# A change to a kernel

A Trainium2 kernel in Tile for eight cores. Each change is traced through the code before it is run; then its result is given, and at the end why.

## The inputs

From the reference program:

~~~python
D_MODEL = 1024
BATCH = 1
SEQ = 256
DEPTH = 1
CHUNK = 64
Q_BLOCK = 128
POOL_WINDOWS = (2, 4, 8, 16)
N_POOL_GROUPS = len(POOL_WINDOWS)
POOL_WIDTH = D_MODEL // 2
POOL_GROUP = POOL_WIDTH // N_POOL_GROUPS
N_HEADS = 4
HEAD_DIM = D_MODEL // 16
V_HEAD_DIM = 2 * HEAD_DIM
QK_WIDTH = N_HEADS * 2 * HEAD_DIM
ATTN_WIDTH = N_HEADS * V_HEAD_DIM
ROT_DIM = HEAD_DIM // 4
ROPE_THETA = 500000.0
N_BRANCHES = 2
IN_WIDTH = POOL_WIDTH + 2 * QK_WIDTH + ATTN_WIDTH + N_BRANCHES * D_MODEL
N_EXPERTS = 32
TOP_K = 4
D_EXPERT = D_MODEL
SWIGLU_LIMIT = 7.0
SWIGLU_ALPHA = 1.702
NORM_EPS = 1e-6
kernel_name = "hybrid_pool_diffattn_moe_block"
_drawn_inputs = setup_float32
def setup_float32(seed: int = 0) -> dict:
    key = jax.random.key(0)
    ks = jax.random.split(key, 26)
    f32 = jnp.float32
    nrm = lambda k, shape, sc: jax.random.normal(k, shape, f32) * sc
    L, D, E, F = DEPTH, D_MODEL, N_EXPERTS, D_EXPERT
    return {
        "x": nrm(ks[0], (BATCH, SEQ, D), 1.0),
        "mix_norm_g": 1.0 + nrm(ks[1], (L, D), 0.05),
        "w_in": nrm(ks[2], (L, D, IN_WIDTH), D ** -0.5),
        "b_branch_gate": nrm(ks[3], (L, N_BRANCHES * D), 0.02),
        "pool_w": nrm(ks[4], (L, N_POOL_GROUPS, POOL_GROUP, POOL_GROUP), POOL_GROUP ** -0.5),
        "pool_scale": 1.0 + nrm(ks[5], (L, POOL_WIDTH), 0.1),
        "pool_up": nrm(ks[6], (L, POOL_WIDTH, D), POOL_WIDTH ** -0.5),
        "q_norm_g": 1.0 + nrm(ks[7], (L, HEAD_DIM), 0.05),
        "k_norm_g": 1.0 + nrm(ks[8], (L, HEAD_DIM), 0.05),
        "lambda_q1": nrm(ks[9], (L, HEAD_DIM), 0.1),
        "lambda_k1": nrm(ks[10], (L, HEAD_DIM), 0.1),
        "lambda_q2": nrm(ks[11], (L, HEAD_DIM), 0.1),
        "lambda_k2": nrm(ks[12], (L, HEAD_DIM), 0.1),
        "subln_g": 1.0 + nrm(ks[13], (L, V_HEAD_DIM), 0.05),
        "attn_up": nrm(ks[14], (L, ATTN_WIDTH, D), ATTN_WIDTH ** -0.5),
        "w_out": nrm(ks[15], (L, D, D), D ** -0.5),
        "ffn_norm_g": 1.0 + nrm(ks[16], (L, D), 0.05),
        "router_w": nrm(ks[17], (L, D, E), D ** -0.5),
        "router_b": nrm(ks[18], (L, E), 0.01),
        "exp_w_gate": nrm(ks[19], (L, E, D, F), D ** -0.5),
        "exp_b_gate": nrm(ks[20], (L, E, F), 0.02),
        "exp_w_up": nrm(ks[21], (L, E, D, F), D ** -0.5),
        "exp_b_up": nrm(ks[22], (L, E, F), 0.02),
        "exp_w_down": nrm(ks[23], (L, E, F, D), F ** -0.5),
        "exp_b_down": nrm(ks[24], (L, E, D), 0.02),
    }
def setup_float32(seed=0):
    import zlib
    import numpy as np
    out = dict(_drawn_inputs(seed))
    spreads = {}
    factors = {'b_branch_gate': 3.16,
     'lambda_k1': 5.419,
     'exp_b_gate': 7.054,
     'exp_b_up': 8.0,
     'exp_b_down': 6.691}
    for name, (base, spread) in spreads.items():
        noise = np.random.default_rng([zlib.crc32(name.encode()), seed]).standard_normal(out[name].shape)
        drawn = base * np.exp(spread * noise) if base else spread * noise
        out[name] = __import__('jax').numpy.asarray(drawn.astype(out[name].dtype))
    for name, factor in factors.items():
        out[name] = (out[name] * factor).astype(out[name].dtype)
    return out
def setup_inputs():
    return {k: jnp.asarray(v).astype(jnp.bfloat16) for k, v in setup_float32(0).items()}
~~~

## The kernel

This version passes the check below.

~~~python
import numpy as np
import ml_dtypes
import concourse.bass as bass
from concourse import mybir
BF = mybir.dt.bfloat16
F32 = mybir.dt.float32
ALU = mybir.AluOpType
ACTF = mybir.ActivationFunctionType
AX = mybir.AxisListType
ALL8 = ("core_a", "core_b", "hbm")
NE = 4
CAP = 64
THR = 64
EPS = 1e-6
DEPTH = 1 << 20
BLOCKS = ((0, 512), (512, 768), (768, 1024))
def input_shard_spec():
    return {
        "w_out": (None, ALL8, None),
        "pool_up": (None, None, ALL8),
        "attn_up": (None, None, ALL8),
        "exp_w_gate": (None, ALL8, None, None),
        "exp_b_gate": (None, ALL8, None),
        "exp_w_up": (None, ALL8, None, None),
        "exp_b_up": (None, ALL8, None),
        "exp_w_down": (None, ALL8, None, None),
        "exp_b_down": (None, ALL8, None),
    }
def _tables():
    bf = ml_dtypes.bfloat16
    core = np.zeros((8, 128, 352), np.float32)
    tok = np.arange(256)
    for c in range(8):
        half = c % 2
        own = half * 128 + np.arange(128)
        w = (2, 4, 8, 16)[c // 2]
        d = own[None, :] - tok[:, None]
        a = ((d >= 0) & (d < w)) / np.minimum(own[None, :] + 1, w) - (d == 0)
        core[c, :, 0:256] = a.reshape(2, 128, 128).transpose(1, 0, 2).reshape(128, 256)
        core[c, :, 256 + half] = 1.0
        for j in range(8):
            core[c, j, 258 + j] = 1.0
        core[c, 8 + c, 266] = 0.5
        core[c, 16 + c, 267] = 0.5
        core[c, 24 + c // 2, 268] = 1.0
        core[c, 28, 269] = 1.0
        for j in range(4):
            core[c, j, 270 + j] = 1.0
        core[c, 2 * half:2 * half + 2, 274] = 1.0
        for h in range(2):
            for i in range(16):
                core[c, 16 * c + i, 288 + 32 * h + 16 * h + i] = 1.0
    com = np.zeros((128, 320), np.float32)
    p = np.arange(128)
    com[:, 0:128] = np.eye(128)
    com[:, 128:256] = (p[:, None] < p[None, :])
    for h in range(2):
        com[:, 256 + 32 * h + 16 * h: 256 + 32 * h + 16 * h + 16] = (p[:, None] % 16 == np.arange(16)[None, :])
    rot = 16
    inv = 500000.0 ** (-np.arange(0, rot, 2, dtype=np.float32) / np.float32(rot))
    ang = np.arange(256, dtype=np.float32)[:, None] * inv[None, :].astype(np.float32)
    cs = np.concatenate([np.cos(ang), np.sin(ang)], 1).astype(np.float32)
    f = np.zeros((128, 208), np.float32)
    f[:, 64:128] = np.where(np.arange(CAP) < THR, np.arange(1, CAP + 1), -1)[None, :]
    f[:, 128:192] = np.arange(1, CAP + 1)[None, :]
    f[:, 0:32] = cs.reshape(2, 128, 16).transpose(1, 0, 2).reshape(128, 32)
    f[:, 192:208] = -f[:, [8, 9, 10, 11, 12, 13, 14, 15, 24, 25, 26, 27, 28, 29, 30, 31]]
    f[:, 32:64] = np.arange(32)[None, :]
    msk = np.zeros((4, 512), np.float32)
    for j in range(4):
        msk[j, 0:128] = (np.arange(128) // 64 == j % 2)
        msk[j, 128:384] = np.where(tok // 64 > j, -30000.0, 0.0)
    for j in range(4):
        msk[j, 384 + 32 * j:416 + 32 * j] = 1.0
    return core.astype(bf), com.astype(bf), f, msk.astype(bf)
def kernel(tc, ins, outs):
    nc = tc.nc
    out = outs[0]
    core_np, com_np, f_np, m_np = _tables()
    t_core = nc.inline_tensor(core_np, name="t_core")
    t_com = nc.inline_tensor(com_np, name="t_com")
    t_m = nc.inline_tensor(m_np, name="t_m")
    t_f = nc.inline_tensor(f_np, name="t_f")
    pid = nc.sync.partition_id()
    gp = [list(range(8))]
    from contextlib import ExitStack
    with ExitStack() as st:
        cp = st.enter_context(tc.sbuf_pool(name="const", bufs=1))
        rp = st.enter_context(tc.sbuf_pool(name="recv", bufs=1))
        wp = st.enter_context(tc.sbuf_pool(name="wts", bufs=1))
        pp = st.enter_context(tc.psum_pool(name="ps", bufs=1))
        def bank(i, shape, dt=F32, name="pb"):
            return pp.tile(shape, dt, name=f"{name}", tag=f"bank{i}")
        every_p = rp.tile([128, 8, 128], BF, name="every_p")
        every_o = rp.tile([128, 8, 128], BF, name="every_o")
        rs1 = rp.tile([128, 2, 1024], BF, name="rs1")
        H2 = rp.tile([128, 2, 1024], BF, name="H2")
        comb4 = rp.tile([128, 2, 4], F32, name="comb4")
        blocks = BLOCKS
        rs2 = [rp.tile([128, 2, hi - lo], BF, name=f"rs2_{lo}") for lo, hi in blocks]
        outg = [rp.tile([128, 2, hi - lo], BF, name=f"outg_{lo}") for lo, hi in blocks]
        cc = st.enter_context(tc.collective(
            replica_groups=gp, sems=5 + 2 * len(BLOCKS),
            shared_outs=[every_p[:], every_o[:], rs1[:], H2[:], comb4[:], *[t[:] for t in rs2 + outg]]))
        S_P, S_O, S_R1, S_H, S_C = cc.sems[:5]
        sems2 = [(cc.sems[5 + 2 * b], cc.sems[6 + 2 * b]) for b in range(len(blocks))]
        xt = cp.tile([128, 2, 1024], BF, name="xt", tag="A4", bufs=1)
        xr = ins["x"][0].rearrange("(h p) d -> p h d", p=128)
        for h in range(2):
            nc.sync.dma_start(out=xt[:, h, :], in_=xr[:, h, :])
        com = cp.tile([128, 320], BF, name="com")
        nc.scalar.dma_start(out=com[:], in_=t_com[:, :])
        core = cp.tile([128, 352], BF, name="core")
        nc.sync.dma_start(out=core[:], in_=t_core[bass.ds(pid, 1), :, :].rearrange("o p f -> p (o f)"))
        rows = cp.tile([28, 128], BF, name="rows")
        nc.scalar.dma_start(out=rows[0:8, :], in_=ins["mix_norm_g"][0].rearrange("(a p) -> a p", p=128))
        nc.scalar.dma_start(out=rows[8:24, :], in_=ins["b_branch_gate"][0].rearrange("(a p) -> a p", p=128))
        nc.scalar.dma_start(out=rows[24:28, :], in_=ins["pool_scale"][0].rearrange("(a p) -> a p", p=128))
        rowb = cp.tile([8, 128], BF, name="rowb")
        nc.vector.memset(rowb[:], 0.0)
        nc.scalar.dma_start(out=rowb[0:1, :], in_=ins["subln_g"][:, :])
        for i, n in enumerate(("lambda_q1", "lambda_k1", "lambda_q2", "lambda_k2")):
            nc.scalar.dma_start(out=rowb[1 + i:2 + i, 0:64], in_=ins[n][:, :])
        nc.scalar.dma_start(out=rowb[5:6, 0:64], in_=ins["q_norm_g"][:, :])
        nc.scalar.dma_start(out=rowb[5:6, 64:128], in_=ins["k_norm_g"][:, :])
        ident = com[:, 0:128]
        Lst = com[:, 128:256]
        ones = cp.tile([128, 128], BF, name="ones")
        nc.vector.memset(ones[:], 1.0)
        onesf = cp.tile([64, 128], F32, name="onesf")
        nc.vector.memset(onesf[:], 1.0)
        half_c = cp.tile([128, 8], F32, name="half_c")
        nc.vector.memset(half_c[:], -0.5)
        ebias = cp.tile([128, 2, NE, 128], BF, name="ebias")
        bd = cp.tile([128, 1024], BF, name="bd")
        nc.vector.memset(ebias[:], 0.0)
        nc.vector.memset(bd[:], 0.0)
        w_in = ins["w_in"][0].rearrange("(a p) f -> p a f", p=128)
        wqkvu = []
        for s, base in enumerate((512, 1024, 1536, 0)):
            t = cp.tile([128, 8, 128], BF, name=f"wq{s}", tag="q6", bufs=6)
            nc.sync.dma_start(out=t[:], in_=w_in[:, :, bass.ds((pid // 2) * 128 + base, 128)])
            wqkvu.append(t)
        wq, wk, wv, wu = wqkvu
        wgt = []
        for s in range(2):
            t = cp.tile([128, 8, 128], BF, name=f"wg{s}", tag="q6", bufs=6)
            nc.sync.dma_start(out=t[:], in_=w_in[:, :, bass.ds(pid * 128 + 2048 + 1024 * s, 128)])
            wgt.append(t)
        cf = cp.tile([128, 208], F32, name="cf")
        nc.gpsimd.dma_start(out=cf[:], in_=t_f[:, :])
        iota = cf[:, 64:128]
        msk = cp.tile([4, 512], BF, name="msk")
        nc.gpsimd.dma_start(out=msk[:], in_=t_m[:, :])
        pw = cp.tile([128, 128], BF, name="pw")
        nc.sync.dma_start(out=pw[:], in_=ins["pool_w"][0, bass.ds(pid // 2, 1)].rearrange("o c d -> c (o d)"))
        pup = cp.tile([128, 4, 128], BF, name="pup")
        nc.sync.dma_start(out=pup[:], in_=ins["pool_up"][0].rearrange("(g p) c -> p g c", p=128))
        aup = cp.tile([128, 4, 128], BF, name="aup")
        nc.sync.dma_start(out=aup[:], in_=ins["attn_up"][0].rearrange("(g p) c -> p g c", p=128))
        wo = cp.tile([128, 1024], BF, name="wo")
        nc.sync.dma_start(out=wo[:], in_=ins["w_out"][0])
        rw = cp.tile([128, 4, 2, 32], BF, name="rw")
        nc.sync.dma_start(out=rw[:].rearrange("p c j e -> p c (j e)"),
                          in_=ins["router_w"][0].rearrange("(c i j) e -> i c (j e)", c=4, j=2))
        wtiles = {}
        wlast = {}
        dmas = []
        def load(key, shape, src):
            t = wp.tile(shape, BF, name="w_%s_%d_%d_%d" % key, tag="w", bufs=56)
            d = nc.sync.dma_start(out=t[:], in_=src)
            dmas.append((d.ins, shape[1] * shape[2] * 256))
            total = 0
            for prev, size in reversed(dmas):
                total += size
                if total > DEPTH:
                    tc.add_manual_dep(d.ins, prev.name, mybir.DependencyInfo(
                        mybir.DependencyClass.Sync, mybir.DependencyReason.DATA), reason="weight queue depth")
                    break
            wtiles[key] = t
        for e in range(NE):
            for k in ("exp_w_gate", "exp_w_up"):
                src = ins[k][0, e].rearrange("(a p) f -> p a f", p=128)
                for q in range(8):
                    load((k, e, q, 0), [128, 1, 1024], src[:, q:q + 1, :])
            src = ins["exp_w_down"][0, e].rearrange("(a p) f -> p a f", p=128)
            if e < NE - 1:
                for q in range(8):
                    load(("d", e, q, 0), [128, 1, 1024], src[:, q:q + 1, :])
            else:
                for b, (lo, hi) in enumerate(blocks):
                    cuts = range(0, 9, 1024 // (hi - lo))
                    for f0, f1 in zip(cuts, cuts[1:]):
                        key = ("d", e, f0, 1000 + lo)
                        load(key, [128, f1 - f0, hi - lo], src[:, f0:f1, lo:hi])
                        for f in range(f0, f1):
                            wlast[lo, f] = wtiles[key][:, f - f0, :]
        def wdown(e, f, lo):
            if e < NE - 1:
                return wtiles["d", e, f, 0][:, 0, :], 0
            return wlast[lo, f], lo
        junk = cp.tile([128, 1024], BF, name="junk")
        ss1 = cp.tile([128, 2], F32, name="ss1")
        hb = cp.tile([128, 2, 1024], BF, name="hb", tag="B4", bufs=1)
        r1 = cp.tile([128, 2], F32, name="r1")
        def rsqrt_of(dst, ss, n, scale):
            nc.vector.tensor_scalar(dst, ss, scale, EPS, ALU.mult, ALU.add)
            return nc.gpsimd.tensor_tensor(dst, dst, half_c[0:dst.shape[0], 0:n], ALU.pow)
        for h in range(2):
            nc.scalar.activation(junk[:], xt[:, h, :], ACTF.Square, accum_out=ss1[:, h:h + 1])
        pow1 = rsqrt_of(r1[:], ss1[:], 2, 1.0 / 1024)
        for h in range(2):
            nc.vector.tensor_scalar(hb[:, h, :], xt[:, h, :], r1[:, h:h + 1], None, ALU.mult)
        colsT = cp.tile([128, 11], F32, name="colsT")
        pc = bank(6, [128, 11], name="pc")
        nc.tensor.matmul(pc[:], rows[:], core[0:28, 258:269], start=True, stop=True)
        nc.vector.tensor_copy(colsT[:], pc[:])
        half_f = cp.tile([128, 3], F32, name="half_f")
        nc.vector.tensor_copy(half_f[:, 0:2], core[:, 256:258])
        nc.vector.tensor_copy(half_f[:, 2:3], core[:, 274:275])
        hT = [cp.tile([128, 2, 256], BF, name=f"hT{i}", tag=f"hx{i}", bufs=1) for i in range(4)]
        for a in range(8):
            pt = bank(a % 4, [128, 256], BF, name=f"pt{a}")
            for h in range(2):
                ht = nc.tensor.transpose(pt[:, 128 * h:128 * h + 128], hb[:, h, 128 * a:128 * a + 128], ident)
            if a % 2 == 0:
                hd = nc.vector.tensor_scalar(hT[a // 2][:, a % 2, :], pt[:], colsT[:, a:a + 1], None, ALU.mult)
            else:
                nc.scalar.activation(hT[a // 2][:, a % 2, :], pt[:], ACTF.Copy, scale=colsT[:, a:a + 1])
        def after(d, e):
            tc.add_manual_dep(d.ins, e.ins.name, mybir.DependencyInfo(
                mybir.DependencyClass.NoSync, mybir.DependencyReason.DATA), reason="order")
            return d
        def after_h(d):
            return after(d, hd)
        pqk = bank(4, [128, 2, 2, 128], name="pqk")
        pv = bank(5, [128, 2, 2, 128], name="pv")
        for dst, j, w in ((pqk, 0, wq), (pqk, 1, wk), (pv, 0, wv), (pv, 1, wu)):
            for h in range(2):
                for a in range(8):
                    ht = nc.tensor.matmul(dst[:, h, j, :], hT[a // 2][:, a % 2, 128 * h:128 * h + 128], w[:, a, :],
                                     start=a == 0, stop=a == 7)
        colsB = cp.tile([128, 8], F32, name="colsB")
        pcb = bank(6, [128, 8], BF, name="pcb")
        after(nc.tensor.transpose(pcb[:], rowb[:], ident[0:8, 0:8]), ht)
        after_h(nc.vector.tensor_copy(colsB[:], pcb[:]))
        lp = cp.tile([64, 2], F32, name="lp")
        nc.vector.tensor_tensor(lp[:], colsB[0:64, 1:5:2], colsB[0:64, 2:5:2], ALU.mult)
        pls = bank(7, [128, 2], name="pls")
        nc.tensor.matmul(pls[:], onesf[:], lp[:], start=True, stop=True)
        s16 = cp.tile([8, 128], BF, name="s16")
        nc.vector.tensor_copy(s16[:], ident[0:8, 5:6].to_broadcast([8, 128]))
        gq = bank(6, [128, 2, 64], name="gq")
        nc.tensor.matmul(gq[:].rearrange("p j d -> p (j d)"), s16[:], rowb[:], start=True, stop=True)
        le = cp.tile([128, 2], F32, name="le")
        nc.scalar.activation(le[:], pls[:], ACTF.Exp)
        lam = cp.tile([128, 1], F32, name="lam")
        nc.vector.tensor_scalar(lam[:], le[:, 1:2], le[:, 0:1], -0.2, ALU.subtract, ALU.add)
        G = cp.tile([128, 2, 4, 64], F32, name="G", tag="t2", bufs=5)
        SN = cp.tile([128, 2, 4, 16], F32, name="SN")
        gq4 = gq[:].unsqueeze(2).to_broadcast([128, 2, 2, 64])
        for h in range(2):
            G4 = G[:, h].rearrange("p (j m) d -> p j m d", j=2)
            S4 = SN[:, h].rearrange("p (j m) d -> p j m d", j=2)
            after_h(nc.vector.tensor_copy(G4, gq4))
            cs, sn, ns = (cf[:, o:o + 8].unsqueeze(1).unsqueeze(1).to_broadcast([128, 2, 2, 8])
                          for o in (16 * h, 16 * h + 8, 192 + 8 * h))
            g1, g2 = gq4[:, :, :, 0:8], gq4[:, :, :, 8:16]
            nc.vector.tensor_tensor(G4[:, :, :, 0:8], g1, cs, ALU.mult)
            nc.vector.tensor_tensor(G4[:, :, :, 8:16], g2, cs, ALU.mult)
            nc.vector.tensor_tensor(S4[:, :, :, 0:8], g2, ns, ALU.mult)
            nc.vector.tensor_tensor(S4[:, :, :, 8:16], g1, sn, ALU.mult)
        isel = cp.tile([128, 2, 128], BF, name="isel")
        for h in range(2):
            nc.vector.tensor_scalar(isel[:, h, :], ident, half_f[:, h:h + 1], None, ALU.mult)
        uind = cp.tile([4, 128], BF, name="uind")
        after_h(nc.vector.tensor_scalar(uind[:], msk[:, 0:128], half_f[0:4, 2:3], None, ALU.mult))
        qT = cp.tile([128, 2, 128], BF, name="qT")
        nc.vector.memset(qT[:], 0.0)
        vu = cp.tile([128, 2, 2, 128], BF, name="vu", tag="vu", bufs=1)
        nc.scalar.copy(vu[:], pv[:])
        ppT = bank(6, [128, 128], name="ppT")
        for h in range(2):
            nc.tensor.matmul(ppT[:], vu[:, h, 1, :], core[:, 128 * h:128 * h + 128], start=h == 0, stop=h == 1)
        pT = cp.tile([128, 128], BF, name="pT")
        nc.scalar.copy(pT[:], ppT[:])
        pyg = bank(6, [128, 128], name="pyg")
        nc.tensor.matmul(pyg[:], pw[:], pT[:], start=True, stop=True)
        mine_p = cp.tile([128, 128], BF, name="mine_p")
        nc.scalar.activation(mine_p[:], pyg[:], ACTF.Copy, scale=colsT[:, 10:11])
        cc.remote_dma_broadcast_einops(every_p[:], mine_p[:], remote_sem=S_P, repeat="R p f -> S p R f")
        sq = cp.tile([128, 8, 64], F32, name="sq", tag="t2", bufs=5)
        qk4 = pqk[:].rearrange("p h j (m d) -> p (h j m) d", m=2)
        nc.scalar.activation(sq[:], qk4, ACTF.Square)
        ssq = cp.tile([128, 8], F32, name="ssq")
        qn = cp.tile([128, 8, 64], F32, name="qn", tag="t2", bufs=5)
        qr = cp.tile([128, 8, 64], BF, name="qr", tag="qr", bufs=1)
        rt = cp.tile([128, 8, 16], F32, name="rt")
        G8 = G[:].rearrange("p h j d -> p (h j) d")
        S8 = SN[:].rearrange("p h j d -> p (h j) d")
        nc.vector.reduce_sum(ssq[:], sq[:], AX.X)
        rsqrt_of(ssq[:], ssq[:], 8, 1.0 / 64)
        nc.vector.tensor_tensor(rt[:, :, 0:8], qk4[:, :, 8:16], S8[:, :, 0:8], ALU.mult)
        nc.vector.tensor_tensor(rt[:, :, 8:16], qk4[:, :, 0:8], S8[:, :, 8:16], ALU.mult)
        nc.vector.tensor_tensor(qn[:], qk4, G8, ALU.mult)
        nc.vector.tensor_tensor(qn[:, :, 0:16], qn[:, :, 0:16], rt[:], ALU.add)
        nc.vector.tensor_tensor(qr[:], qn[:], ssq[:].unsqueeze(2).to_broadcast([128, 8, 64]), ALU.mult)
        pkT = bank(0, [128, 256], BF, name="pkT")
        pqT = bank(1, [128, 128], name="pqT")
        qr5 = qr[:].rearrange("p (h j m) d -> p h j (m d)", h=2, j=2)
        for h in range(2):
            nc.tensor.transpose(pkT[:, 128 * h:128 * h + 128], qr5[:, h, 1, :], ident)
        for h in range(2):
            nc.tensor.matmul(pqT[:], qr5[:, h, 0, :], isel[:, h, :], start=h == 0, stop=h == 1)
        kT = cp.tile([128, 256], BF, name="kT")
        nc.vector.tensor_copy(kT[:], pkT[:])
        for m in range(2):
            nc.scalar.copy(qT[64 * m:64 * m + 64, m, :], pqT[64 * m:64 * m + 64, :])
        psc = bank(2, [128, 2, 256], name="psc")
        for m in range(2):
            nc.tensor.matmul(psc[:, m, :], uind[:], msk[:, 128:384], start=m == 0, stop=False, skip_group_check=True)
        for m in range(2):
            nc.tensor.matmul(psc[:, m, :], qT[:, m, :], kT[:], start=False, stop=True, skip_group_check=True)
        mx = cp.tile([128, 2], F32, name="mx")
        nc.vector.reduce_max(mx[:], psc[:], AX.X)
        nmx = cp.tile([128, 2], F32, name="nmx")
        nc.vector.tensor_scalar(nmx[:], mx[:], -0.125, None, ALU.mult)
        ex = cp.tile([128, 2, 256], F32, name="ex", tag="t2", bufs=5)
        sm = cp.tile([128, 2], F32, name="sm")
        for m in range(2):
            nc.scalar.activation(ex[:, m, :], psc[:, m, :], ACTF.Exp, bias=nmx[:, m:m + 1], scale=0.125,
                                 accum_out=sm[:, m:m + 1])
        rs = cp.tile([128, 2], F32, name="rs")
        nc.vector.reciprocal(rs[:], sm[:])
        nc.vector.tensor_tensor(rs[:, 1:2], rs[:, 1:2], lam[:], ALU.mult)
        t1 = cp.tile([128, 256], F32, name="t1")
        nc.vector.tensor_scalar(t1[:], ex[:, 1, :], rs[:, 1:2], None, ALU.mult)
        ab = cp.tile([128, 256], BF, name="ab")
        nc.vector.scalar_tensor_tensor(ab[:], ex[:, 0, :], rs[:, 0:1], t1[:], ALU.mult, ALU.add)
        paT = bank(0, [128, 256], BF, name="paT")
        for h in range(2):
            nc.tensor.transpose(paT[:, 128 * h:128 * h + 128], ab[:, 128 * h:128 * h + 128], ident)
        aT = cp.tile([128, 256], BF, name="aT")
        nc.vector.tensor_copy(aT[:], paT[:])
        po = bank(1, [128, 128], name="po")
        for h in range(2):
            nc.tensor.matmul(po[:], aT[:, 128 * h:128 * h + 128], vu[:, h, 0, :], start=h == 0, stop=h == 1)
        so = cp.tile([128, 1], F32, name="so")
        nc.scalar.activation(junk[:, 0:128], po[:], ACTF.Square, accum_out=so[:])
        rsqrt_of(so[:], so[:], 1, 1.0 / 128)
        ob = cp.tile([128, 128], BF, name="ob")
        nc.vector.tensor_scalar(ob[:], po[:], so[:], 0.8, ALU.mult, ALU.mult)
        poT = bank(0, [128, 128], BF, name="poT")
        nc.tensor.transpose(poT[:], ob[:], ident)
        mine_o = cp.tile([128, 128], BF, name="mine_o")
        nc.vector.tensor_scalar(mine_o[:], poT[:], colsB[:, 0:1], None, ALU.mult)
        cc.remote_dma_broadcast_einops(every_o[:], mine_o[:], remote_sem=S_O, repeat="R p f -> S p R f")
        rb = cp.tile([1, 32], BF, name="rb")
        after(nc.gpsimd.dma_start(out=rb[:], in_=ins["router_b"][:, :]), pow1)
        g2r = cp.tile([4, 256], BF, name="g2r")
        after(nc.gpsimd.dma_start(out=g2r[:], in_=ins["ffn_norm_g"][0].rearrange("(c f) -> c f", c=4)), pow1)
        after(nc.gpsimd.dma_start(out=ebias[0:8, 0], in_=ins["exp_b_gate"][0].rearrange("e (a p) -> a e p", p=128)), pow1)
        after(nc.gpsimd.dma_start(out=ebias[0:8, 1], in_=ins["exp_b_up"][0].rearrange("e (a p) -> a e p", p=128)), pow1)
        after(nc.gpsimd.dma_start(out=bd[0:NE, :], in_=ins["exp_b_down"][0]), pow1)
        blk = cp.tile([128, 8, 64], BF, name="blk")
        nc.vector.tensor_copy(blk[:], ident[:, 0:8].unsqueeze(2).to_broadcast([128, 8, 64]))
        pg = bank(7, [128, 2, 256], name="pg")
        for s in range(2):
            for a in range(8):
                nc.tensor.matmul(pg[:, s, :], wgt[s][:, a, :], hT[a // 2][:, a % 2, :], start=a == 0, stop=a == 7)
        th = cp.tile([128, 2, 256], F32, name="th", tag="t2", bufs=5)
        for s in range(2):
            nc.scalar.activation(th[:, s, :], pg[:, s, :], ACTF.Tanh, bias=colsT[:, 8 + s:9 + s], scale=0.5)
        py = bank(3, [128, 2, 256], name="py")
        cc.wait_inc(S_P, 16, acquire=[every_p[:]])
        ep = every_p[:].rearrange("p r f -> p (r f)")
        eo = every_o[:].rearrange("p r f -> p (r f)")
        for g in range(4):
            nc.tensor.matmul(py[:, 0, :], pup[:, g, :], ep[:, 256 * g:256 * g + 256], start=g == 0, stop=g == 3)
        cc.wait_inc(S_O, 16, acquire=[every_o[:]])
        for g in range(4):
            nc.tensor.matmul(py[:, 1, :], aup[:, g, :], eo[:, 256 * g:256 * g + 256], start=g == 0, stop=g == 3)
        mg = cp.tile([128, 2, 256], F32, name="mg", tag="t2", bufs=5)
        for s in range(2):
            nc.vector.scalar_tensor_tensor(mg[:, s, :], th[:, s, :], 1.0, py[:, s, :], ALU.add, ALU.mult)
        mT = cp.tile([128, 256], BF, name="mT")
        nc.vector.tensor_tensor(mT[:], mg[:, 0, :], mg[:, 1, :], ALU.add)
        part = cp.tile([128, 2, 1024], BF, name="part", tag="B4", bufs=1)
        for h in range(2):
            for n in range(2):
                px = bank(4 + 2 * h + n, [128, 512], name=f"px{h}{n}")
                nc.tensor.matmul(px[:], mT[:, 128 * h:128 * h + 128], wo[:, 512 * n:512 * n + 512], start=True, stop=True)
                if n == 0:
                    nc.vector.tensor_scalar(part[:, h, 512 * n:512 * n + 512], px[:], 0.5, None, ALU.mult)
                else:
                    nc.scalar.mul(part[:, h, 512 * n:512 * n + 512], px[:], 0.5)
        cc.remote_dma_broadcast_einops(rs1[:], part[:], remote_sem=S_R1, rearrange="R (S p) h c -> S (R p) h c")
        px2 = bank(0, [128, 256], name="px2")
        for first in (True, False):
            for q in range(4):
                for h in range(2):
                    lhs = core[:, 288 + 32 * h:320 + 32 * h] if first else com[:, 256 + 32 * h:288 + 32 * h]
                    rhs = (xt if first else rs1)[:, h, 256 * q:256 * q + 256]
                    nc.tensor.matmul(px2[32 * q:32 * q + 32, :], lhs, rhs, start=first and h == 0,
                                     stop=not first and h == 1, skip_group_check=True)
            if first:
                pg2 = bank(1, [128, 256], name="pg2")
                nc.tensor.matmul(pg2[:], msk[:, 384:512], g2r[:], start=True, stop=True)
                g2b = cp.tile([128, 256], F32, name="g2b")
                nc.scalar.copy(g2b[:], pg2[:])
                sumq = cp.tile([128, 4, 32], F32, name="sumq")
                nc.vector.reduce_sum(sumq[:, 0, :], ident.rearrange("p (j m) -> p m j", j=4), AX.X)
                for j in range(1, 4):
                    nc.vector.tensor_copy(sumq[:, j, :], sumq[:, 0, :])
                cc.wait_inc(S_R1, 16, acquire=[rs1[:]])
        s2 = cp.tile([128, 2], F32, name="s2")
        nc.scalar.activation(junk[:, 0:256], px2[:], ACTF.Square, accum_out=s2[:, 0:1])
        x2 = cp.tile([128, 256], F32, name="x2")
        nc.vector.tensor_copy(x2[:], px2[:])
        ps2 = bank(1, [128, 1], name="ps2")
        nc.tensor.matmul(ps2[:], sumq[:].rearrange("p j m -> p (j m)"), s2[:, 0:1], start=True, stop=True)
        xg = cp.tile([128, 256], F32, name="xg")
        nc.vector.tensor_scalar(s2[:, 1:2], ps2[:], 1.0 / 1024, EPS, ALU.mult, ALU.add)
        nc.gpsimd.tensor_tensor(s2[:, 1:2], s2[:, 1:2], half_c[:, 0:1], ALU.pow)
        nc.vector.tensor_tensor(xg[:], x2[:], g2b[:], ALU.mult)
        h2 = cp.tile([128, 256], BF, name="h2")
        nc.vector.tensor_scalar(h2[:], xg[:], s2[:, 1:2], None, ALU.mult)
        for q in range(4):
            for h in range(2):
                cc.remote_dma_broadcast_einops(H2[:, h, 256 * q:256 * q + 256], h2[32 * q + 16 * h:32 * q + 16 * h + 16, :],
                                               remote_sem=S_H, repeat="R p c -> S (R p) c")
        ph2 = bank(2, [128, 2, 128], BF, name="ph2")
        for j in range(2):
            nc.tensor.transpose(ph2[:, j, :], h2[:, j::2], ident)
        h2T = cp.tile([128, 2, 128], BF, name="h2T")
        nc.vector.tensor_copy(h2T[:], ph2[:])
        pl = bank(3, [32, 32], name="pl")
        nc.tensor.matmul(pl[:], ones[0:1, 0:32], rb[:], start=True, stop=False)
        for q in range(4):
            for j in range(2):
                nc.tensor.matmul(pl[:], h2T[:, j, 32 * q:32 * q + 32], rw[:, q, j, :], start=False,
                                 stop=q == 3 and j == 1)
        lg = cp.tile([32, 32], F32, name="lg")
        nc.vector.tensor_copy(lg[:], pl[:])
        m8 = cp.tile([32, 8], F32, name="m8")
        nc.vector.max(m8[:], lg[:])
        i8 = cp.tile([32, 8], mybir.dt.uint32, name="i8")
        nc.vector.max_index(i8[:], m8[:], lg[:])
        i4 = cp.tile([32, 4], F32, name="i4")
        nc.vector.tensor_copy(i4[:], i8[:, 0:4])
        nm = cp.tile([32, 1], F32, name="nm")
        nc.vector.tensor_scalar(nm[:], m8[:, 0:1], -1.0, None, ALU.mult)
        e4 = cp.tile([32, 4], F32, name="e4")
        se = cp.tile([32, 1], F32, name="se")
        nc.scalar.activation(e4[:], m8[:, 0:4], ACTF.Exp, bias=nm[:], accum_out=se[:])
        nc.vector.reciprocal(se[:], se[:])
        oh = cp.tile([32, 4, 32], F32, name="oh")
        nc.vector.tensor_tensor(oh[:], cf[0:32, 32:64].unsqueeze(1).to_broadcast([32, 4, 32]),
                                i4[:].unsqueeze(2).to_broadcast([32, 4, 32]), ALU.is_equal)
        nc.vector.tensor_tensor(oh[:], oh[:], e4[:].unsqueeze(2).to_broadcast([32, 4, 32]), ALU.mult)
        cb = cp.tile([32, 32], F32, name="cb")
        nc.vector.reduce_sum(cb[:], oh[:].rearrange("p k e -> p e k"), AX.X)
        nc.vector.tensor_scalar(cb[:], cb[:], se[:], None, ALU.mult)
        for h in range(2):
            cc.remote_dma_broadcast_einops(comb4[:, h, :], cb[16 * h:16 * h + 16, :], remote_sem=S_C,
                                           rearrange="R p (S e) -> S (R p) e")
        cc.wait_inc(S_H, 128, acquire=[H2[:]])
        cc.wait_inc(S_C, 32, acquire=[comb4[:]])
        sel = cp.tile([128, 2, 4], BF, name="sel")
        nc.vector.tensor_scalar(sel[:], comb4[:], 0.0, None, ALU.is_gt)
        ppos = bank(0, [128, 2, 4], name="ppos")
        nc.tensor.matmul(ppos[:, 0, :], Lst, sel[:, 0, :], start=True, stop=True)
        nc.tensor.matmul(ppos[:, 1, :], ones[:], sel[:, 0, :], start=True, stop=False)
        nc.tensor.matmul(ppos[:, 1, :], Lst, sel[:, 1, :], start=False, stop=True)
        pcnt = bank(3, [128, 4], name="pcnt")
        for h in range(2):
            nc.tensor.matmul(pcnt[:], ones[:], sel[:, h, :], start=h == 0, stop=h == 1)
        nover = cp.tile([128, 8], F32, name="nover")
        over = cp.tile([128, 4, 4], F32, name="over")
        for k in range(4):
            nc.vector.tensor_scalar(over[:, :, k], pcnt[:], float(THR + CAP * k), None, ALU.is_gt)
        nc.vector.reduce_sum(nover[:, 0:4], over[:], AX.X)
        nc.vector.reduce_sum(nover[:, 4:5], over[:].rearrange("p e k -> p (e k)"), AX.X)
        nover_i = cp.tile([128, 8], mybir.dt.int32, name="nover_i")
        nc.vector.tensor_copy(nover_i[:, 0:5], nover[:, 0:5])
        slot = cp.tile([128, 8], F32, name="slot")
        nc.vector.scalar_tensor_tensor(slot[:], ppos[:].rearrange("p h e -> p (h e)"), 1.0,
                                       sel[:].rearrange("p h e -> p (h e)"), ALU.add, ALU.mult)
        P = cp.tile([128, 2, 4 * CAP], BF, name="P")
        for e in range(NE):
            nc.vector.tensor_tensor(P[:, :, CAP * e:CAP * e + CAP], iota.unsqueeze(1).to_broadcast([128, 2, CAP]),
                                    slot[:].rearrange("p (h e) -> p h e", h=2)[:, :, e:e + 1].to_broadcast([128, 2, CAP]),
                                    ALU.is_equal)
        P8 = P[:].rearrange("p h (e s) -> p (h e) s", e=4)
        cw = cp.tile([128, 8], F32, name="cw")
        nc.vector.tensor_scalar(cw[:], comb4[:].rearrange("p h e -> p (h e)"), 0.5, None, ALU.mult)
        Pw = cp.tile([128, 2, 4 * CAP], BF, name="Pw")
        cpad = cp.tile([128, 2, 128], BF, name="cpad")
        nc.vector.memset(cpad[:], 0.0)
        XT = []
        def gather(e):
            px = bank(2 + e, [128, 8, CAP], name=f"pxt{e}")
            x_ = cp.tile([128, 8, CAP], BF, name=f"XT{e}", tag=f"hx{e}", bufs=1)
            for i in range(2):
                for a in range(4 * i, 4 * i + 4):
                    for h in range(2):
                        nc.tensor.matmul(px[:, a, :], H2[:, h, 128 * a:128 * a + 128], P[:, h, CAP * e:CAP * e + CAP],
                                         start=h == 0, stop=h == 1)
                if i == 0:
                    nc.vector.tensor_copy(x_[:, 0:4, :], px[:, 0:4, :])
                else:
                    nc.scalar.copy(x_[:, 4:8, :], px[:, 4:8, :])
            XT.append(x_)
        gather(0)
        gather(1)
        def gate_up(e, bias, wpiece, xs):
            res = []
            for j, k in enumerate(("exp_w_gate", "exp_w_up")):
                ps = bank(j, [128, 512], name=f"pgu{e}_{j}")
                nc.tensor.matmul(ps[:], bias(j), blk[:].rearrange("p f s -> p (f s)"), start=True, stop=False, skip_group_check=True)
                for a in range(8):
                    w = wpiece(k, a)
                    for f in range(8):
                        nc.tensor.matmul(ps[:, 64 * f:64 * f + 64], w[:, 128 * f:128 * f + 128],
                                         xs(a), start=False, stop=a == 7, skip_group_check=True)
                res.append(ps)
            pg_, pu_ = res
            g = cp.tile([128, 512], F32, name="ge", tag="q6", bufs=6)
            nc.vector.tensor_scalar(g[:], pg_[:], 7.0, None, ALU.min)
            t = cp.tile([128, 512], F32, name="te", tag="q6", bufs=6)
            nc.scalar.activation(t[:], g[:], ACTF.Tanh, scale=0.851)
            u = cp.tile([128, 512], F32, name="ue", tag="q6", bufs=6)
            nc.vector.tensor_scalar(u[:], pu_[:], 7.0, -7.0, ALU.min, ALU.max)
            nc.vector.scalar_tensor_tensor(t[:], t[:], 1.0, g[:], ALU.add, ALU.mult)
            a_ = cp.tile([128, 8, CAP], BF, name="ae", tag="ae", bufs=2)
            nc.vector.scalar_tensor_tensor(a_[:].rearrange("p f s -> p (f s)"), u[:], 1.0, t[:], ALU.add, ALU.mult)
            return a_
        part2 = [cp.tile([128, 2, hi - lo], BF, name=f"part2_{lo}", tag=("A4", "hx0", "hx1")[i], bufs=1) for i, (lo, hi) in enumerate(blocks)]
        fin = [cp.tile([128, 256], BF, name=f"fin_{lo}") for lo, hi in blocks]
        orr = out[0].rearrange("(h p) d -> p h d", p=128)
        def overflow():
            total = nc.values_load(nover_i[0:1, 4:5], min_val=0, max_val=16)
            with tc.If(total > 0):
                with tc.For_i(0, NE, 1) as e:
                    rest = cp.tile([128, 2], F32, name="rest")
                    nc.vector.tensor_scalar(rest[:], slot[:].rearrange("p (h e) -> p h e", h=2)[:, :, bass.ds(e, 1)]
                                            .rearrange("p h o -> p (h o)"), float(-THR), None, ALU.add)
                    we = cp.tile([128, 2], F32, name="we")
                    nc.vector.tensor_copy(we[:], cw[:].rearrange("p (h e) -> p h e", h=2)[:, :, bass.ds(e, 1)]
                                          .rearrange("p h o -> p (h o)"))
                    eb = cp.tile([128, 2, 128], BF, name="eb", tag="qr", bufs=1)
                    nc.vector.memset(eb[:], 0.0)
                    for j, k in enumerate(("exp_b_gate", "exp_b_up")):
                        nc.gpsimd.dma_start(out=eb[0:8, j, :], in_=ins[k][0, bass.ds(e, 1)].rearrange("o (a p) -> (o a) p", p=128))
                    n_e = nc.values_load(nover_i[0:1, bass.ds(e, 1)], min_val=0, max_val=4)
                    with tc.For_i(0, n_e, 1):
                        Po = cp.tile([128, 2, CAP], BF, name="Po")
                        Pwo = cp.tile([128, 2, CAP], BF, name="Pwo")
                        for h in range(2):
                            nc.vector.tensor_scalar(Po[:, h, :], cf[:, 128:192], rest[:, h:h + 1], None, ALU.is_equal)
                            nc.vector.tensor_scalar(Pwo[:, h, :], Po[:, h, :], we[:, h:h + 1], None, ALU.mult)
                        nc.vector.tensor_scalar(rest[:], rest[:], float(-CAP), None, ALU.add)
                        pxo = bank(2, [128, 8, CAP], name="pxo")
                        for a in range(8):
                            for h in range(2):
                                nc.tensor.matmul(pxo[:, a, :], H2[:, h, 128 * a:128 * a + 128], Po[:, h, :],
                                                 start=h == 0, stop=h == 1)
                        XO = cp.tile([128, 8, CAP], BF, name="XO", tag="ae", bufs=2)
                        nc.vector.tensor_copy(XO[:], pxo[:])
                        pto = bank(3, [128, 256], BF, name="pto")
                        for i in range(2):
                            for h in range(2):
                                nc.tensor.transpose(pto[64 * i:64 * i + 64, 128 * h:128 * h + 128], Pwo[:, h, :], ident)
                        PTo = cp.tile([128, 256], BF, name="PTo", tag="vu", bufs=1)
                        nc.vector.tensor_copy(PTo[:], pto[:])
                        def piece(k, q):
                            t = cp.tile([128, 2, 1024], BF, name="wo_piece", tag="A4" if q % 2 == 0 else "B4", bufs=1)
                            nc.gpsimd.dma_start(out=t[:], in_=ins[k][0, bass.ds(e, 1), 256 * q:256 * q + 256, :]
                                                .rearrange("o (a p) f -> p (o a) f", p=128))
                            return t
                        held = {}
                        def half_piece(k, a):
                            if a % 2 == 0:
                                held[0] = piece(k, a // 2)
                            return held[0][:, a % 2, :]
                        ao = gate_up("o", lambda j: eb[:, j, :], half_piece, lambda a: XO[:, a, :])
                        yo_ = [bank(2 + n, [128, 512], name=f"yo{n}") for n in range(2)]
                        for q in range(4):
                            w = piece("exp_w_down", q)
                            for n in range(2):
                                for i in range(2):
                                    nc.tensor.matmul(yo_[n][64 * i:64 * i + 64, :], ao[:, 2 * q + i, :],
                                                     w[:, i, 512 * n:512 * n + 512], start=q == 0, stop=q == 3,
                                                     skip_group_check=True)
                        yo = cp.tile([128, 1024], BF, name="yo", tag="t2", bufs=5)
                        for n in range(2):
                            nc.vector.tensor_copy(yo[:, 512 * n:512 * n + 512], yo_[n][:])
                        for n in range(2):
                            for h in range(2):
                                nc.tensor.matmul(acc[h][n][:], PTo[:, 128 * h:128 * h + 128],
                                                 yo[:, 512 * n:512 * n + 512], start=False, stop=False,
                                                 skip_group_check=True)
        flip = [0]
        def evac(dst, src):
            flip[0] ^= 1
            if flip[0]:
                nc.vector.tensor_copy(dst, src)
            else:
                nc.scalar.copy(dst, src)
        def tables():
            gather(2)
            gather(3)
            nc.vector.tensor_tensor(Pw[:].rearrange("p h (e s) -> p (h e) s", e=4), P8,
                                    cw[:].unsqueeze(2).to_broadcast([128, 8, CAP]), ALU.mult)
            nc.vector.tensor_copy(cpad[:, :, 0:4], comb4[:])
            pwt = [bank(6 + i, [128, 2, 256], BF, name=f"pwt{i}") for i in range(2)]
            pct = bank(2, [128, 256], BF, name="pct")
            for e in range(NE):
                for i in range(2):
                    for h in range(2):
                        nc.tensor.transpose(pwt[e // 2][64 * i:64 * i + 64, e % 2, 128 * h:128 * h + 128],
                                            Pw[:, h, CAP * e:CAP * e + CAP], ident)
            for h in range(2):
                nc.tensor.transpose(pct[:, 128 * h:128 * h + 128], cpad[:, h, :], ident)
            PwT = cp.tile([128, 4, 256], BF, name="PwT")
            for i in range(2):
                nc.vector.tensor_copy(PwT[:, 2 * i:2 * i + 2, :], pwt[i][:])
            combT = cp.tile([128, 256], BF, name="combT")
            nc.scalar.copy(combT[:], pct[:])
            acc = [[bank(4 + 2 * h + n, [128, 512], name=f"acc{h}{n}") for n in range(2)] for h in range(2)]
            for h in range(2):
                for n in range(2):
                    nc.tensor.matmul(acc[h][n][:], combT[:, 128 * h:128 * h + 128], bd[:, 512 * n:512 * n + 512],
                                     start=True, stop=False, skip_group_check=True)
            return PwT, acc
        for e in range(NE):
            if e == 2:
                overflow()
            act = gate_up(e, lambda j: ebias[:, j, e, :], lambda k, a: wtiles[k, e, a, 0][:, 0, :],
                          lambda a: XT[e][:, a, :])
            if e == 0:
                PwT, acc = tables()
            yb = [bank(2 + n, [128, 512], name=f"yb{e}{n}") for n in range(2)]
            y = cp.tile([128, 1024], BF, name="y", tag="t2", bufs=5)
            last = e == NE - 1
            for b, (blo, bhi) in enumerate(blocks if last else ((0, 1024),)):
                spans = [(lo, min(bhi, (lo // 512 + 1) * 512)) for lo in range(blo, bhi) if lo == blo or lo % 512 == 0]
                for q in range(4):
                    for lo, hi in spans:
                        n = lo // 512
                        for i in range(2):
                            f = 2 * q + i
                            w, off = wdown(e, f, lo)
                            nc.tensor.matmul(yb[n][64 * i:64 * i + 64, lo - 512 * n:hi - 512 * n], act[:, f, :],
                                             w[:, lo - off:hi - off], start=q == 0, stop=q == 3, skip_group_check=True)
                for lo, hi in spans:
                    n = lo // 512
                    evac(y[:, lo:hi], yb[n][:, lo - 512 * n:hi - 512 * n])
                for lo, hi in spans:
                    n = lo // 512
                    for h in range(2):
                        nc.tensor.matmul(acc[h][n][:, lo - 512 * n:hi - 512 * n], PwT[:, e, 128 * h:128 * h + 128],
                                         y[:, lo:hi], start=False, stop=last, skip_group_check=True)
                if not last:
                    continue
                s_r, s_o = sems2[b]
                for lo, hi in spans:
                    n = lo // 512
                    for h in range(2):
                        evac(part2[b][:, h, lo - blo:hi - blo], acc[h][n][:, lo - 512 * n:hi - 512 * n])
                cc.remote_dma_broadcast_einops(rs2[b][:], part2[b][:], remote_sem=s_r,
                                               rearrange="R (S p) h c -> S (R p) h c")
        for b, (blo, bhi) in enumerate(blocks):
            s_r, s_o = sems2[b]
            cc.wait_inc(s_r, 16, acquire=[rs2[b][:]])
            q0, q1 = blo // 256, bhi // 256
            rows_ = slice(32 * q0, 32 * q1)
            pf = bank(b % 2, [128, 256], name=f"pf{b}")
            for q in range(q0, q1):
                for h in range(2):
                    nc.tensor.matmul(pf[32 * q:32 * q + 32, :], com[:, 256 + 32 * h:288 + 32 * h],
                                     rs2[b][:, h, 256 * q - blo:256 * q - blo + 256], start=h == 0, stop=h == 1,
                                     skip_group_check=True)
            nc.vector.tensor_tensor(fin[b][rows_, :], pf[rows_, :], x2[rows_, :], ALU.add)
            for q in range(q0, q1):
                for h in range(2):
                    cc.remote_dma_broadcast_einops(outg[b][:, h, 256 * q - blo:256 * q - blo + 256],
                                                   fin[b][32 * q + 16 * h:32 * q + 16 * h + 16, :], remote_sem=s_o,
                                                   repeat="R p c -> S (R p) c")
            cc.wait_inc(s_o, 32 * (q1 - q0), acquire=[outg[b][:]])
            nc.sync.dma_start(out=orr[:, :, blo:bhi], in_=outg[b][:])
~~~

## The check

Each version is built for the chip and then run in the instruction-level simulator with its race detector on. The run must end, and the outputs must be finite and agree with the reference within bounds. A version can fail by a data race, a semaphore race, a deadlock, NaN or inf, wrong values, a read of memory that it has not written, or a refusal by the build. The simulator fills memory that was never written with NaN and refuses most reads of bytes that still belong to an earlier tile. Tile gives a tile its slot at its first write; tiles of one tag take their slots in the order in which the code first writes them, while other ready work may be reordered; a deadlock over slots is found when the kernel is built. The race detector takes semaphore waits and drains, with what follows from them, as order. Queue order serves between TensorE's matmuls and transposes, except in the row-tile case below; on another engine it does not order a compute instruction's write after an earlier compute instruction's read, whatever the distance. It also counts as data races, when nothing orders them, two engines on one PSUM bank and 32-partition quadrant, reads included; two matmuls from different row tiles of one tiling mode into one bank and quadrant; and two Pool instructions in which different Q7 cores both read or both write the same 16 partitions, the cores being counted from each operand's start partition. A wait on an engine's compute instruction covers its earlier compute instructions. Most reads of SBUF or PSUM bytes last written under another tensor's name are refused, padding included.

## Change 1, to the kernel above

~~~diff
--- before.py
+++ after.py
@@ -233,6 +233,10 @@
             return d
         def after_h(d):
             return after(d, hd)
+        def warm(n, d):
+            pd = bank(7, [128, 256], name="pd")
+            for _ in range(n):
+                after(nc.tensor.matmul(pd[:], ones[:], com[:, 0:256], start=True, stop=True), d)
         pqk = bank(4, [128, 2, 2, 128], name="pqk")
         pv = bank(5, [128, 2, 2, 128], name="pv")
         for dst, j, w in ((pqk, 0, wq), (pqk, 1, wk), (pv, 0, wv), (pv, 1, wu)):
@@ -438,8 +442,9 @@
         nc.tensor.matmul(pl[:], ones[0:1, 0:32], rb[:], start=True, stop=False)
         for q in range(4):
             for j in range(2):
-                nc.tensor.matmul(pl[:], h2T[:, j, 32 * q:32 * q + 32], rw[:, q, j, :], start=False,
-                                 stop=q == 3 and j == 1)
+                mm = nc.tensor.matmul(pl[:], h2T[:, j, 32 * q:32 * q + 32], rw[:, q, j, :], start=False,
+                                      stop=q == 3 and j == 1)
+        warm(18, mm)
         lg = cp.tile([32, 32], F32, name="lg")
         nc.vector.tensor_copy(lg[:], pl[:])
         m8 = cp.tile([32, 8], F32, name="m8")
@@ -565,7 +570,7 @@
                             for h in range(2):
                                 nc.tensor.matmul(pxo[:, a, :], H2[:, h, 128 * a:128 * a + 128], Po[:, h, :],
                                                  start=h == 0, stop=h == 1)
-                        XO = cp.tile([128, 8, CAP], BF, name="XO", tag="ae", bufs=2)
+                        XO = cp.tile([128, 8, CAP], BF, name="XO", tag="hx0", bufs=1)
                         nc.vector.tensor_copy(XO[:], pxo[:])
                         pto = bank(3, [128, 256], BF, name="pto")
                         for i in range(2):
@@ -634,12 +639,12 @@
                                      start=True, stop=False, skip_group_check=True)
             return PwT, acc
         for e in range(NE):
-            if e == 2:
-                overflow()
             act = gate_up(e, lambda j: ebias[:, j, e, :], lambda k, a: wtiles[k, e, a, 0][:, 0, :],
                           lambda a: XT[e][:, a, :])
             if e == 0:
                 PwT, acc = tables()
+            if e == 2:
+                overflow()
             yb = [bank(2 + n, [128, 512], name=f"yb{e}{n}") for n in range(2)]
             y = cp.tile([128, 1024], BF, name="y", tag="t2", bufs=5)
             last = e == NE - 1
~~~

### Trace

1. The hunks, in order.
   - Hunk 1 adds `warm(n, d)`: a PSUM tile `pd` [128, 256] F32 with tag bank7, and n matmuls of `ones` by `com[:, 0:256]`, each tied to `d` by `after`.
   - Hunk 2 names the router matmul `mm` and calls `warm(18, mm)`.
   - Hunk 3 moves `XO` from tag `ae` (bufs 2) to tag `hx0` (bufs 1).
   - Hunk 4 moves `overflow()` at e == 2 from before `gate_up` to after it, ahead of `yb`.

2. Operands of `warm`. `ones` is [128, 128] BF, filled by `nc.vector.memset(ones[:], 1.0)`. `com` is [128, 320] BF, filled whole by the DMA from `t_com`, so columns 0..255 are written. K = 128, M = 128, N = 256. The output is 256 × 4 = 1024 bytes, half of one 2 KiB bank, and TensorE may write PSUM. All operands are legal and written under their own names.

3. Who holds bank 7 around `pd`? The code order of first writes is `pls`, `pg`, `px11` (4 + 2 + 1), `pd`, `pwt1` (6 + 1), `acc11` (4 + 2 + 1). `px11` is read last by `nc.scalar.mul(part[:, h, 512 * n:...], px[:], 0.5)`. Could `pd` collide with that ScalarE read? `pd` takes its slot only on release of `px11`, which depends on that read. Besides, `mm` needs h2T, then px2, which needs rs1, which is sent from `part`. The order is by waits.

4. The 18 matmuls write one tile on one engine from a full-height row tile, so queue order serves. Each has `start=True`, and the Trainium skill's PSUM page says that clears bits over the bank; no other group is open in bank 7, since `pl` is in bank 3. Nobody reads `pd`; its release depends only on its matmuls. `pwt1` then follows on the same engine, and its transposes cover both 64-partition halves, both e % 2 planes and both h before `tensor_copy(PwT...)`. `acc11` restarts with `start=True`. No stale name is read.

5. Can `after` make a cycle? It makes each dummy follow `mm`, the last router matmul (q = 3, j = 1). `mm` depends on nothing in bank 7 later than `px11`. The edge is NoSync between two TensorE instructions. Closed.

6. Slots of `ae` with `act` of e = 2 alive across `overflow`. First writes: act0, act1, act2, then `ao` in the loop, then act3. act0's readers are the e = 0 down matmuls, so act2 takes its slot. `ao` needs act1's slot, whose readers are the e = 1 down matmuls, all before the If. The live set is act2 plus `ao`, two of two slots. With `XO` still in `ae` it would be three; hunk 3 removes that.

7. `XO` in `hx0`. Order there: hT0, XT0, XO, part2 of block 512 (the second entry of `("A4", "hx0", "hx1")`). XT0 is read only by `gate_up(0)`, long finished. `XO` is 8 × 64 × 2 = 1024 bytes, hT0 is 2 × 256 × 2 = 1024, and part2_512 is 1024, so there is no growth. part2_512 is first written in e = 3, after the If, and both h halves are written before the send. `fin`, rs2 and outg are untouched.

8. Banks over the move. `gate_up(2)` writes banks 0 and 1; `g` and `u` read them. `gate_up("o")` takes banks 0 and 1 next, after those reads. `pxo` and `pto`, then `yo0` and `yo1`, use banks 2 and 3 after yb of e = 1 was evacuated by `evac`; yb of e = 2 is first written after the If. The open `acc` groups in banks 4..7 are only added to with `start=False`, as before.

9. Other tags in the If. `q6` has six slots; ge/te/ue of e = 2 and of "o" make six at most. `t2` has five; y0, y1 and `yo` fit. A4 and B4 hold finished xt and part; part2_0 comes at e = 3.

10. Could weight loads stall? There are 72 + 16 + 8 = 96 tiles on 56 slots. Tiles 56..95 replace tiles 0..39, ending with e = 1's up pieces. All of those are consumed before `gate_up(2)`, so its pieces 56..63 arrive and no load needs anything behind the If. Closed.

11. Names and values. `acc` is bound at e = 0. The loop variable `e` in `overflow` is local, so `act`, `XT[e]` and `wdown(e...)` keep 2. `overflow` adds into `acc` before e = 2's contribution either way, so the sum is the same up to order.

12. Weighing. No fault was found. The riskiest new access is `ao` taking an `ae` slot beside the live act2; it closes on `XO` being `tag="hx0"`. Next is `pd` in bank 7, closed by the release of `px11`. The forecast is a pass.

Verdict before the run: it passes the check (chance of passing: 91 in 100).

### Result

The version passed the check.

## Why change 1 passed

A near version deadlocked:

~~~text
concourse.bass_interp.DeadlockException: Deadlock detected!
Tile XO_1474 (needed by I-1403, BassTileConditionalBlock from kernel.py::548) is waiting for a slot of tag 'ae' of pool 'const' (bufs=2); only 1 of that tag's slots is held (by ae_1387), but this control-flow block can't start until as many are free as its body uses.
If the tiles on a line above must be live at the same time, raise bufs= for their tag or give some of them another tag.
Core 0, ins I-1676, InstMatmult from kernel.py::659 deadlocked waiting for instruction I-1644, InstMatmult from kernel.py::597 to start in instruction I-1676
[cut]
~~~

From that version to this one:

~~~diff
--- before.py
+++ after.py
@@ -571,5 +571,5 @@
                                 nc.tensor.matmul(pxo[:, a, :], H2[:, h, 128 * a:128 * a + 128], Po[:, h, :],
                                                  start=h == 0, stop=h == 1)
-                        XO = cp.tile([128, 8, CAP], BF, name="XO", tag="ae", bufs=2)
+                        XO = cp.tile([128, 8, CAP], BF, name="XO", tag="hx0", bufs=1)
                         nc.vector.tensor_copy(XO[:], pxo[:])
                         pto = bank(3, [128, 256], BF, name="pto")
~~~

The change is likeliest to break at tag `ae`, which has `bufs=2`. With `overflow()` moved behind `gate_up` at e == 2, that expert's `act` is already written when the block is reached. It is read only by the `yb` matmuls that come after the block, so it holds one slot across the whole block.

The message states the deciding rule: a control-flow block "can't start until as many are free as its body uses". In the near version the body first writes `XO` and then `ao`, both of tag `ae`, so it needs two free slots while `ae_1387` holds one. That slot comes free only after matmuls that are held behind the block (the message shows the one at line 659 waiting for the one at line 597, inside the block, to start), so the build reports a deadlock. `ae_1387` is likely expert 2's activation; the message does not name the expert.

The line `name="XO", tag="hx0", bufs=1` lowers the body's need to one `ae` slot, for `ao`, and one is free. The `hx0` slot is free as well: `XT0` is last read in expert 0's `gate_up`, and block 512's `part2` is first written at e == 3.

In the kernel before the change, `XO` with tag `ae` was safe because `overflow()` stood ahead of expert 2's `gate_up`. Both earlier activations have their last reads in the down matmuls of experts 0 and 1, so both slots could come free.

On a chip. No chip run of this version is shown, and a pass in the simulator leaves that open.

The trace in hindsight. The forecast was right, and step 6 decided it with the right tag and lines.

One sentence of step 6 is false: "With `XO` still in `ae` it would be three", said of the live set. `XO` is last read by the matmuls of `gate_up("o"...)`, and `ao` is written from their results, so at most two are live: act2 with `XO`, then act2 with `ao`. Three is one held slot plus the two that the block asks for at its start.

The other counts hold: 96 weight tiles on 56 slots, 1024 bytes for each `hx0` tile named, and `pd` fourth in bank 7, after `pls`, `pg` and `px11`. The pass settles, for the simulator, the doubt about bank 7, and the one about `hx0` as far as the run took the If.

To carry over. When a conditional block is moved past a tile's first write while that tile's readers stay behind the block, add the slots held across it to all the slots of the tag that its body uses, even where the body's own tiles are not live together.
